# A change to a kernel

A Trainium2 kernel in raw Bass. Each change is traced through the code before it is run; then its result is given, and at the end why.

## The inputs

From the reference program:

~~~python
D_MODEL = 2048
BATCH = 1
SEQ = 1024
DEPTH = 1
D_MIX = D_MODEL
HEAD_DIM = 64
RWKV_WIDTH = D_MIX // 2
RWKV_HEADS = RWKV_WIDTH // HEAD_DIM
DECAY_LORA = 64
ICLR_LORA = 64
ATTN_WIDTH = D_MIX - RWKV_WIDTH
ATTN_Q_HEADS = ATTN_WIDTH // HEAD_DIM
GQA_GROUP = 8
ATTN_KV_HEADS = ATTN_Q_HEADS // GQA_GROUP
KV_WIDTH = ATTN_KV_HEADS * HEAD_DIM
WINDOW = 128
BLOCK = 128
RMS_EPS = 1e-5
LNX_EPS = 64e-5
NEG_INF = -1e30
RWKV_COLS = 4 * RWKV_WIDTH + DECAY_LORA + ICLR_LORA
ATTN_COLS = 2 * ATTN_WIDTH + 2 * KV_WIDTH
IN_COLS = RWKV_COLS + ATTN_COLS
kernel_name = "hymba_rwkv7_swa_sink_alibi_block"
_drawn_inputs = setup_inputs
def setup_inputs(seed: int = 0) -> dict:
    key = jax.random.key(seed)
    ks = jax.random.split(key, 20)
    f32 = jnp.float32
    L = DEPTH
    x = jax.random.normal(ks[0], (BATCH, SEQ, D_MODEL), f32)
    norm_gain = 1.0 + 0.05 * jax.random.normal(ks[1], (L, D_MODEL), f32)
    w_in = jax.random.normal(ks[2], (L, D_MODEL, IN_COLS), f32) * D_MODEL ** -0.5
    mu_rwkv = jax.random.uniform(ks[3], (L, RWKV_COLS), f32)
    w0 = jax.random.uniform(ks[4], (L, RWKV_WIDTH), f32, minval=-4.0, maxval=1.0)
    w_up = jax.random.normal(ks[5], (L, DECAY_LORA, RWKV_WIDTH), f32) * 0.5 * DECAY_LORA ** -0.5
    a0 = 0.5 * jax.random.normal(ks[6], (L, RWKV_WIDTH), f32)
    a_up = jax.random.normal(ks[7], (L, ICLR_LORA, RWKV_WIDTH), f32) * 0.5 * ICLR_LORA ** -0.5
    k_k = 0.85 + 0.05 * jax.random.normal(ks[8], (L, RWKV_WIDTH), f32)
    k_a = 1.0 + 0.05 * jax.random.normal(ks[9], (L, RWKV_WIDTH), f32)
    r_k = -0.04 + 0.02 * jax.random.normal(ks[10], (L, RWKV_HEADS, HEAD_DIM), f32)
    lnx_gain = 1.0 + 0.05 * jax.random.normal(ks[11], (L, RWKV_WIDTH), f32)
    lnx_bias = 0.01 * jax.random.normal(ks[12], (L, RWKV_WIDTH), f32)
    attn_sinks = 0.5 * jax.random.normal(ks[13], (L, ATTN_Q_HEADS), f32)
    w_out = jax.random.normal(ks[14], (L, D_MIX, D_MODEL), f32) * D_MIX ** -0.5
    final_gain = 1.0 + 0.05 * jax.random.normal(ks[15], (D_MODEL,), f32)
    return {"x": x, "norm_gain": norm_gain, "w_in": w_in, "mu_rwkv": mu_rwkv, "w0": w0,
            "w_up": w_up, "a0": a0, "a_up": a_up, "k_k": k_k, "k_a": k_a, "r_k": r_k,
            "lnx_gain": lnx_gain, "lnx_bias": lnx_bias, "attn_sinks": attn_sinks,
            "w_out": w_out, "final_gain": final_gain}
def setup_inputs(seed=0):
    import zlib
    import numpy as np
    out = dict(_drawn_inputs(seed))
    spreads = {}
    factors = {'w_up': 4.345,
     'k_k': 32.098,
     'k_a': 3.496,
     'r_k': 4.218,
     'lnx_gain': 3.563,
     'lnx_bias': 26.272,
     'attn_sinks': 6.888}
    for name, (base, spread) in spreads.items():
        noise = np.random.default_rng([zlib.crc32(name.encode()), seed]).standard_normal(out[name].shape)
        drawn = base * np.exp(spread * noise) if base else spread * noise
        out[name] = __import__('jax').numpy.asarray(drawn.astype(out[name].dtype))
    for name, factor in factors.items():
        out[name] = (out[name] * factor).astype(out[name].dtype)
    return out
~~~

## The kernel

This version passes the check below. Parts that the changes do not touch are left out, as marked.

~~~python
import math
from contextlib import ExitStack
import concourse.bass as bass
import numpy as np
from concourse import mybir
from concourse.bass import ds
F32 = mybir.dt.float32
F32R = mybir.dt.float32r
U8 = mybir.dt.uint8
ALU = mybir.AluOpType
ACT = mybir.ActivationFunctionType
AX = mybir.AxisListType.X
P = 128
T = 1024
D = 2048
KC = D // P
HD = 64
# ... lines 18 to 26 left out
BT = 128
NB = T // BT
NC_ = T // C
SUB = 16
HALF = T // 2
# ... lines 32 to 46 left out
def constants():
# ... lines 48 to 53 left out
    s, u = r % C, np.arange(C)[None, :]
    t["amask"] = np.concatenate([s <= u, s < u, s < u, s <= u], axis=1)
    for m in (16, 32):
        t[f"m{m}"] = (r // (2 * m) == c // (2 * m)) & (r % (2 * m) >= m) & (c % (2 * m) < m)
    key = np.arange(2 * BT)[None, :]
    d = BT + r - key
    t["dist"] = np.where((d >= 0) & (d < BT), d, 1e33)
    t["head_of"] = (r // HD == np.arange(2)[None, :])
    return np.concatenate([t[n].astype(np.float32) for n in CONSTS], axis=1)
def after(n, per, k):
    return n * per + k
def stage_a(nc, io, scr, pc_all, consts):
# ... lines 66 to 73 stand in the diff
        w_hi = [sb(f"w_hi{i}", [P, KH * P], F32R) for i in range(2)]
        w_lo = [sb(f"w_lo{i}", [P, KH * P], F32R) for i in range(2)]
        rms = sb("rms", [P, T])
        keep = sb("keep", [P, T], U8)
        lora = sb("lora", [P, T])
        raw = sb("raw", [P, T + 1])
        r = sb("r", [P, T])
        k = sb("k", [P, T])
        v = sb("v", [P, T])
        g = sb("g", [P, T])
        s1 = sb("s1", [P, T])
        s2 = sb("s2", [P, T])
# ... lines 86 to 92 left out
        inv2 = sb("inv2", [P, 2 * NB])
        eps = sb("eps", [P, 1])
        cst = consts
# ... lines 96 to 98 left out
        psum = ctx.enter_context(nc.psum_tensor("psum_a", [P, 8, HALF], F32))
# ... lines 100 to 144 left out
        with nc.Block() as block:
            @block.sync
            def _(sp):
                def load_half(t, half, first):
                    if not first:
                        if half == 0:
                            sp.wait_ge(w_ready[1], t)
                        else:
                            sp.wait_ge(w_ready[0], t + 1)
                    elif half == 1:
                        sp.wait_ge(w_ready[0], 1)
                    sp.dma_start(w_raw[:], io["w_in"][ds(t, 1), half].rearrange("a p n -> (a p) n")
                                 ).then_inc(w_landed, 16)
                sp.dma_start(par1[:], io["par1"]).then_inc(par_landed, 16)
                sp.dma_start(cst[:], io["consts"]).then_inc(par_landed, 16)
                sp.dma_start(par[:], io["par"]).then_inc(par_landed, 16)
                load_half(0, 0, True)
                for c in range(KC):
                    if c == 2:
                        load_half(0, 1, True)
                    if c >= 4:
                        sp.wait_ge(x_ready, c - 3)
                        sp.wait_ge(x_squared, c - 3)
                    sp.dma_start(x_in[c % 4][:], io["x_t"][c]).then_inc(x_landed[c % 4], 16)
                with sp.Fori(1, TILES) as t:
# ... lines 170 to 172 left out
            def _(pool):
                def store(n, name, src):
                    pool.wait_ge(made[name], after(n, 1, 1))
                    pool.sem_inc(stores_begun, 1)
                    if name in ("K", "B", "R", "KK"):
                        dst = scr["KB" if name in ("K", "B") else "QR"]
                        dst = dst[:, :, ds(n, 1)].rearrange("b p j s t -> p (b j) s t")
                        src = src[:].rearrange("p (b s t) -> p b s t", b=NB, s=2)
                        dst = dst[:, :, 0:4:3, :] if name in ("K", "R") else dst[:, :, 1:3, :]
                    else:
                        dst = scr[name][:, :, ds(n, 1)].rearrange("b p j t -> p (b j) t")
                        src = src.rearrange("p (b t) -> p b t", b=NB)
                    if name in ("K", "R"):
                        for c in range(2):
                            pool.dma_start(dst[:, :, c], src[:, :, c]).then_inc(stored[name], 16)
                    else:
                        if name in ("KK", "B"):
                            dst = dst.rearrange("p b s t -> p b (s t)")
                            src = src.rearrange("p b s t -> p b (s t)")
                        pool.dma_start(dst, src).then_inc(stored[name], 16)
                def pair(n, first):
# ... lines 194 to 196 left out
                    pool.dma_start(lora_up[:], io["lora_up"][ds(n, 1)].rearrange("a p n -> (a p) n")
# ... lines 198 to 208 left out
                for i in range(2):
                    pool.wait_ge(kv_made, i + 1)
                    pool.dma_start(scr["KVA"][i], raw[:, 1:T + 1]).then_inc(kv_stored, 16)
# ... lines 212 to 219 left out
            def _(act):
                def high_half(t, half, first=False):
                    act.wait_ge(w_landed, 32 * t + 16 * (half + 1))
                    if not first:
                        act.wait_ge(w_used[half], t)
                    nc.scalar.activation(w_hi[half][:], w_raw[:], ACT.Copy).then_inc(w_high[half], 1)
                def p(n, name):
                    return par[:, ds(n, 1), PAR.index(name)]
                act.wait_ge(par_landed, 48)
                high_half(0, 0, True)
                for c in range(KC):
                    if c == 2:
                        high_half(0, 1, True)
# ... lines 233 to 236 left out
                    nc.scalar.activation(x_hi[:, c], x_in[c % 4][:], ACT.Copy,
                                         scale=par1[:, c:c + 1]).then_inc(x_high, 1)
                high_half(1, 0)
                high_half(1, 1)
# ... lines 241 to 244 left out
                high_half(2, 0)
                high_half(2, 1)
                def pair(n, first):
                    t = TP * n + PRO
                    high_half(t, 0)
                    high_half(t, 1)
# ... lines 251 to 260 left out
                    high_half(t + 1, 0)
# ... lines 262 to 265 left out
                    high_half(t + 1, 1)
                    high_half(t + 2, 0)
                    high_half(t + 2, 1)
# ... lines 269 to 271 left out
                    for i in (3, 4):
                        high_half(t + i, 0)
                        high_half(t + i, 1)
# ... lines 275 to 277 left out
                    high_half(t + 5, 0)
                    high_half(t + 5, 1)
# ... lines 280 to 285 left out
            def _(dve):
# ... lines 287 to 291 left out
                def low_half(t, half):
                    dve.wait_ge(w_high[half], t + 1)
                    nc.vector.tensor_tensor(w_lo[half][:], w_raw[:], w_hi[half][:].bitcast(F32),
                                            ALU.subtract).then_inc(w_ready[half], 1)
                def p(n, name):
                    return par[:, ds(n, 1), PAR.index(name)]
                def read_tile(t, dst, scale=None):
                    dve.wait_ge(tile_done, t + 1)
                    src = banks(2 * _parity(t))
                    if scale is None:
                        ins = nc.vector.tensor_tensor(dst, src, rms[:], ALU.mult)
                    else:
                        ins = nc.vector.scalar_tensor_tensor(dst, src, scale, rms[:], ALU.mult, ALU.mult)
# ... lines 305 to 312 left out
                def shift(dst, mu):
                    then(nc.vector.tensor_tensor(dst, raw[:, 0:T], raw[:, 1:T + 1], ALU.subtract))
# ... lines 315 to 321 left out
                low_half(0, 0)
                dve.wait_ge(par_landed, 48)
                for c in range(KC):
                    if c == 2:
                        low_half(0, 1)
                    dve.wait_ge(x_high, c + 1)
                    nc.vector.scalar_tensor_tensor(x_lo[:, c], x_in[c % 4][:], par1[:, c:c + 1],
                                                   x_hi[:, c].bitcast(F32), ALU.mult, ALU.subtract
# ... lines 330 to 337 left out
                low_half(1, 0)
                low_half(1, 1)
# ... lines 340 to 343 left out
                low_half(2, 0)
                low_half(2, 1)
# ... lines 346 to 348 left out
                def pair(n, first):
                    t = TP * n + PRO
                    low_half(t, 0)
                    low_half(t, 1)
# ... lines 353 to 370 left out
                    low_half(t + 1, 0)
                    low_half(t + 1, 1)
# ... lines 373 to 377 left out
                    low_half(t + 2, 0)
                    low_half(t + 2, 1)
# ... lines 380 to 386 left out
                    nc.vector.tensor_copy(pc_all[:, ds(n, 1)].rearrange("p a c -> p (a c)"),
# ... lines 388 to 392 left out
                    then(nc.vector.tensor_scalar(a[:], a[:], 1.0, p(n, "k_a"), ALU.subtract, ALU.mult))
# ... lines 394 to 396 left out
                    low_half(t + 3, 0)
# ... lines 398 to 403 left out
                    low_half(t + 3, 1)
# ... lines 405 to 410 left out
                    then(nc.vector.tensor_scalar(inv2[:], psum[:, 4, 0:2 * NB], 1e-24, None, ALU.max))
                    then(nc.vector.reciprocal(inv2[:], inv2[:]))
                    spread = grow[:].rearrange("p (b d) -> p b d", d=HD)
                    then(nc.vector.tensor_copy(spread, inv2[:].unsqueeze(2).broadcast_to([P, 2 * NB, HD])))
                    dve.sem_inc(inv_ready, 1)
                    low_half(t + 4, 0)
                    low_half(t + 4, 1)
# ... lines 418 to 422 left out
                    low_half(t + 5, 0)
# ... lines 424 to 440 left out
                    low_half(t + 5, 1)
# ... lines 442 to 460 left out
            def _(pe):
                def project(t, parity, pace=False, reuse=True):
                    if reuse:
                        pe.wait_ge(tile_read, t - 1)
                    for half in range(2):
                        pe.wait_ge(w_ready[half], t + 1)
                        for kk in range(KH):
# ... lines 468 to 470 left out
                            cols = slice(kk * P, (kk + 1) * P)
                            for wt, xt in ((w_hi, x_hi), (w_hi, x_lo), (w_lo, x_hi)):
                                for h in range(2):
                                    mm = nc.tensor.matmul(
                                        psum[:, 2 * parity + h], wt[half][:, cols],
                                        xt[:, c, h * HALF:(h + 1) * HALF],
# ... lines 477 to 481 left out
                def const(name):
                    return cst[:, slice(*CONSTS[name])]
                project(0, 0, pace=True, reuse=False)
                pe.wait_ge(x_summed, KC)
                for h in range(2):
                    mm = nc.tensor.matmul(psum[:, 4 + h], const("mean"), acc[:, h * HALF:(h + 1) * HALF],
# ... lines 488 to 491 left out
                def pair(n, first):
# ... lines 493 to 500 left out
                    for i in range(2):
                        rows = slice(i * LORA, (i + 1) * LORA)
                        for h in range(2):
                            mm = nc.tensor.matmul(psum[:, 4 + 2 * i + h], lora_up[rows, :],
                                                  lora[rows, h * HALF:(h + 1) * HALF],
# ... lines 506 to 512 left out
                    for b_ in range(NB):
# ... lines 514 to 518 left out
                    for b_ in range(NB):
                        mm = nc.tensor.matmul(banks(4)[:, b_ * P:(b_ + 1) * P],
                                              grow[:, b_ * P:(b_ + 1) * P], const("ident"),
                                              start=True, stop=True)
                    mm.then_inc(norm_done, 1)
                    pe.wait_ge(rkr_ready, after(n, 1, 1))
                    pe.wait_ge(sigma_a, after(n, 1, 1))
                    for h in range(2):
                        mm = nc.tensor.matmul(psum[:, 6 + h], const("same_head"),
                                              s1[:, h * HALF:(h + 1) * HALF], start=True, stop=True)
                    mm.then_inc(bonus_done, 1)
                    project(t + 4, 1)
                    project(t + 5, 0)
# ... lines 532 to 538 stand in the diff
        def sem(name):
            return ctx.enter_context(nc.semaphore("b_" + name))
        kb = sb("kb", [P, PAIRS, 4 * C])
        qr = sb("qr", [P, PAIRS, 4 * C])
        qr_s = sb("qr_s", [P, PAIRS, 4 * C])
        vt = sb("vt", [P, PAIRS, BT])
        gs = sb("gs", [P, PAIRS, BT])
        bs = sb("bs", [P, PAIRS, BT])
        q = sb("q", [P, PAIRS, BT])
        sa = sb("sa", [P, PAIRS, BT])
        kw = sb("kw", [P, 2, 2 * BT])
        vw = sb("vw", [P, 2 * BT])
# ... lines 551 to 571 left out
        score = [sb(f"score{i}", [P, 4, 2 * BT]) for i in range(2)]
# ... lines 573 to 579 left out
        psum = ctx.enter_context(nc.psum_tensor("psum_b", [P, 8, HALF], F32))
        SCORE, PRODUCT, TURNED_P, U, F, ZY = (0, 1), (2, 3), (2, 3), 4, 5, (6, 7)
# ... lines 582 to 613 left out
        def const(name):
            return cst[:, slice(*CONSTS[name])]
        def many(ap, n):
            return ap.unsqueeze(1).broadcast_to([P, n, ap.shape[1]])
        def sides(c):
            u = C if c == 0 else 0
            return slice(u, u + C), slice(C - u, 2 * C - u)
# ... lines 621 to 625 left out
        def inversion_order():
            order = [("Y", 0), ("Y", 1)]
            for g in range(GROUPS):
                order += [("D", g), ("DT", g)]
                if g + 2 < GROUPS:
                    order.append(("Y", g + 2))
            order += [("Y2", 0), ("Y2", 1)]
            for g in range(GROUPS):
                order.append(("DT2", g))
                if g + 2 < GROUPS:
                    order.append(("Y2", g + 2))
# ... lines 637 to 646 left out
        with nc.Block() as block:
            def rounds(engine, round_, count=None):
                round_(0, 0, True, False)
                base = count[0] + count[1] if count else 0
                with engine.Fori(0, NB // 2 - 1) as m:
# ... lines 652 to 657 left out
                if count:
                    count[0], count[1] = base + (NB - 2) * count[2], 0
                round_(NB - 1, 1, False, True)
            @block.sync
            def _(sp):
                def load(n, name, dst, src):
                    sp.dma_start(dst, src).then_inc(landed[name], 16)
                def need(semaphore, value):
                    sp.wait_ge(semaphore, value)
                    sp.sem_inc(apart, 1)
                def whole(name, n):
                    return scr[name][ds(n, 1)].rearrange("a p j t -> (a p) j t")
                def whole4(name, n):
                    return scr[name][ds(n, 1)].rearrange("a p j s t -> (a p) j (s t)")
# ... lines 672 to 675 left out
                def load_attention(n, first=False):
                    load(n, "q", q[:], whole("Q", n))
                    if first:
                        window, cols = slice(0, BT), slice(BT, 2 * BT)
                    else:
                        window, cols = ds((n - 1) * BT, 2 * BT), slice(0, 2 * BT)
                    for i in range(2):
                        load(n, "kw", kw[i * HD:(i + 1) * HD, :, cols],
                             scr["KVA"][0, :, window].rearrange("(h d) t -> d h t", h=2))
                    load(n, "vw", vw[:, cols], scr["KVA"][1, :, window])
                def blocks_out(n, parity, first=False):
# ... lines 687 to 689 left out
                    for i in range(P // SUB):
                        rows = slice(i * SUB, (i + 1) * SUB)
                        sp.dma_start(scr["L"][i].rearrange("h s t -> s h t"),
# ... lines 693 to 696 left out
                    sp.dma_start(sub_l[:], scr["L"].rearrange("i h s t -> (i h) s t")).then_inc(l_in, 16)
                def blocks_back(n, first=False):
                    need(sub_done, after(n, 1, 1))
                    sp.dma_start(scr["X"].rearrange("i h a s t -> (i h) a s t"), sub_x[:]).then_inc(x_out, 16)
# ... lines 701 to 706 left out
                    for i in range(P // SUB):
                        rows = slice(i * SUB, (i + 1) * SUB)
                        sp.dma_start(x16[rows, :, :, i * SUB:(i + 1) * SUB].rearrange("s h a t -> s (h a) t"),
                                     scr["X"][i].rearrange("h a s t -> s (h a) t")).then_inc(x_in, 16)
# ... lines 711 to 729 left out
                sp.dma_start(sinks[:], io["sinks"]).then_inc(sinks_landed, 16)
# ... lines 731 to 735 left out
                rounds(sp, round_)
            @block.gpsimd
            def _(pool):
# ... lines 739 to 743 left out
                def inverses(n, first=False):
# ... lines 745 to 749 left out
                    for s in range(SUB - 1):
# ... lines 751 to 756 left out
                        then(nc.gpsimd.tensor_tensor(rows, rows, t, ALU.subtract))
# ... lines 758 to 768 left out
                def round_(n, parity, first, last):
# ... lines 770 to 778 left out
                    for c in range(2):
# ... lines 780 to 785 left out
                        pc = pc_all[:, :, ds(2 * n + c, 1)]
                        for i in range(2):
                            half = slice(i * HD, (i + 1) * HD)
                            then(nc.gpsimd.tensor_tensor(state_d[half], state[half, :, i],
                                                         pc[half].broadcast_to([HD, PAIRS, HD]), ALU.mult))
                        pool.sem_inc(decayed, 1)
                    if not last:
                        inverses(n + 1)
                then(nc.gpsimd.memset(sub_ident[:], 0.0))
                then(nc.gpsimd.affine_select(sub_ident[:], sub_ident[:], pattern=[[1, SUB], [-1, SUB]],
                                             compare_op=ALU.not_equal, fill=1.0, base=0,
                                             channel_multiplier=0))
                then(nc.gpsimd.memset(sub_x[:], 0.0))
                then(nc.gpsimd.memset(state[:], 0.0))
                then(nc.gpsimd.memset(x16[:], 0.0))
                pool.sem_inc(inited, 1)
# ... lines 802 to 807 stand in the diff
                    return nc.scalar.activation(dst, src, ACT.Copy, scale=scale)
                def exponentials(n, first, i):
                    lo = BT if first else 0
                    act.wait_ge(negmax, after(n, 4, i + 1))
                    for hh in range(4):
                        at = 4 * i + hh
                        s = score[i % 2][:, hh, lo:]
                        nc.scalar.activation(s, s, ACT.Exp, bias=top[:, 1, at:at + 1],
                                             accum_out=top[:, 2, at:at + 1])
                    heads = slice(4 * i, 4 * i + 4)
                    nc.scalar.activation(top[:, 3, heads], part[:, heads], ACT.Exp).then_inc(p_ready, 1)
                def turned_p(n, first, i):
# ... lines 820 to 823 left out
                def mix_out(n, group):
                    return scr["MIX"][ds(n, 1), :, group * PAIRS:(group + 1) * PAIRS].rearrange(
# ... lines 826 to 841 left out
                def rows_out(n, c):
                    _, vs = sides(c)
                    for i in range(2):
                        act.wait_ge(y_full, after(n, 4, 2 * c + i + 1))
                        src = psum[vs, ZY[i]].rearrange("p (h d) -> p h d", d=HD)
                        copy(y[vs, 8 * i:8 * i + 8], src).then_inc(y_read, 1)
# ... lines 848 to 886 left out
                squares(NB)
                roots(NB)
                act.wait_ge(mix_ready, NB)
                act.dma_start(mix_out(NB - 1, 0), mix[:]).then_inc(mix_stored, 16)
                act.wait_ge(mix_stored, 16 * (NB + 1))
                act.wait_ge(mixa_stored, 16 * NB)
            @block.vector
            def _(dve):
# ... lines 895 to 912 left out
                def gated(n):
# ... lines 914 to 916 left out
                    for i in range(2):
                        dve.wait_ge(yt_full, after(n - 1, 2, i + 1))
                        js = slice(4 * i, 4 * i + 4)
                        then(nc.vector.tensor_tensor(mix[:, js], psum[:, 4 + i].rearrange("p (j t) -> p j t", t=BT),
# ... lines 921 to 924 left out
                def softmax_scores(n, first, i):
                    lo = BT if first else 0
                    w = 2 * BT - lo
                    for par_ in range(2):
                        dve.wait_ge(s_full, after(n, 8, 2 * i + par_ + 1))
                        for jj in range(2):
                            hh = 2 * par_ + jj
                            slope = 2.0 ** (-8.0 * (quad_head(i, hh) + 1) / HEADS)
                            src = psum[:, SCORE[par_], jj * w:(jj + 1) * w]
                            ins = nc.vector.scalar_tensor_tensor(
                                score[i % 2][:, hh, lo:], const("dist")[:, lo:], -slope, src,
# ... lines 936 to 938 left out
                    heads = slice(4 * i, 4 * i + 4)
                    then(nc.vector.tensor_reduce(top[:, 0, heads], score[i % 2][:, :, lo:], AX, ALU.max))
                    then(nc.vector.scalar_tensor_tensor(top[:, 1, heads], top[:, 0, heads], -1.0,
                                                        neg_sinks[:, heads], ALU.mult, ALU.min))
                    then(nc.vector.tensor_tensor(part[:, heads], top[:, 1, heads], neg_sinks[:, heads],
                                                 ALU.subtract))
                    dve.sem_inc(negmax, 1)
                def outputs(n, i):
                    heads = slice(4 * i, 4 * i + 4)
# ... lines 948 to 966 left out
                def level(n, i):
                    kind, g = ORDER[i]
                    hs = slice(4 * g, 4 * g + 4)
                    dve.wait_ge(lev_full, after(n, LEV, i + 1))
                    src = psum[:, lev_bank(i)].rearrange("p (h t) -> p h t", t=P)
                    if kind in ("Y", "Y2"):
                        mask = const("m16" if kind == "Y" else "m32")
                        ins = nc.vector.tensor_tensor(ym[:, hs], src, many(mask, 4), ALU.mult)
                    elif kind == "D":
                        ins = nc.vector.tensor_tensor(x32[:, hs], x16[:, hs, 0], src, ALU.subtract)
                    elif kind == "DT":
                        ins = nc.vector.tensor_tensor(xt[:, hs], x16[:, hs, 1], src, ALU.subtract)
                    else:
                        ins = nc.vector.tensor_tensor(xt[:, hs], xt[:, hs], src, ALU.subtract)
# ... lines 981 to 989 left out
                def new_state(n, c):
                    pc = pc_all[:, :, ds(2 * n + c, 1)]
# ... lines 992 to 996 left out
                    for i in range(2):
                        half = slice(i * HD, (i + 1) * HD)
# ... lines 999 to 1001 left out
                def round_(n, parity, first, last):
# ... lines 1003 to 1036 left out
                    for i in range(2):
                        js = slice(4 * i, 4 * i + 4)
                        dve.wait_ge(ot_full, after(n, 2, i + 1))
                        then(nc.vector.tensor_tensor(mix_a[:, js], psum[:, ZY[i]].rearrange("p (j t) -> p j t", t=BT),
# ... lines 1041 to 1051 left out
                mean(NB)
                variance(NB)
                deviation(NB)
                gated(NB)
            @block.tensor
            def _(pe):
                ident = const("ident")
                def turn(dst, src):
                    return nc.tensor.transpose(dst, src, ident)
# ... lines 1061 to 1075 left out
                def scores(n, first, i):
                    lo = BT if first else 0
                    w = 2 * BT - lo
                    if i >= 1:
                        pe.wait_ge(s_read, after(n, 4, i))
                    for par_ in range(2):
                        rows = slice(par_ * HD, (par_ + 1) * HD)
                        for jj in range(2):
                            j = 2 * i + jj
                            mm = nc.tensor.matmul(psum[:, SCORE[par_], jj * w:(jj + 1) * w], q[rows, j],
                                                  kw[rows, j // 4, lo:], start=True, stop=True)
                        mm.then_inc(s_full, 1)
                def turn_p(n, first, i, m):
# ... lines 1089 to 1092 left out
                    for hh in (2 * m, 2 * m + 1):
                        for wnd in ((1,) if first else (0, 1)):
                            mm = turn(psum[:, TURNED_P[m], at:at + P], score[i % 2][:, hh, wnd * BT:(wnd + 1) * BT])
# ... lines 1096 to 1112 left out
                def products(n, g):
# ... lines 1114 to 1119 left out
                    for jj in range(2):
                        j = 2 * g + jj
                        for c in range(2):
                            for par_ in range(2):
                                rows = slice(par_ * HD, (par_ + 1) * HD)
# ... lines 1125 to 1157 left out
                def z(n, c, am):
                    us, _ = sides(c)
                    cols = slice(c * P, (c + 1) * P)
# ... lines 1161 to 1189 left out
                def f(n, c):
                    if c == 1:
                        pe.wait_ge(o_read, after(n, 4, 2))
                    for i in range(2):
                        pe.wait_ge(u_read, after(n, 4, 2 * c + i + 1))
                        for hh in range(8):
                            h = 8 * i + hh
                            half = slice((h % 2) * HD, (h % 2 + 1) * HD)
# ... lines 1198 to 1210 left out
                def round_(n, parity, first, last):
# ... lines 1212 to 1229 left out
                    if not first:
                        turn(psum[:, TURNED_P[0], 0:P], vw[:, 0:BT])
                    turn(psum[:, TURNED_P[0], P:2 * P], vw[:, BT:]).then_inc(va_full, 1)
# ... lines 1233 to 1284 left out
                                      o[:, 2 * j:2 * j + 2].rearrange("p h d -> p (h d)"))
                        mm.then_inc(ot_full, 1)
                pe.wait_ge(inited, 2)
                for g in range(GROUPS):
                    products(0, g)
                rounds(pe, round_)
                pe.wait_ge(u_read, 4 * NB)
                pe.wait_ge(state_read, 2 * NB)
                turn_y(NB)
def stage_c(nc, io, scr, cst):
    with ExitStack() as ctx:
        def sb(name, shape, dt=F32):
# ... lines 1297 to 1303 stand in the diff
        w_hi = [sb(f"w_hi{i}", [P, KH * P], F32R) for i in range(2)]
        w_lo = [sb(f"w_lo{i}", [P, KH * P], F32R) for i in range(2)]
        x_in = sb("x_in", [P, HALF])
        xn = sb("xn", [P, KC, HALF])
        sq = sb("sq", [P, HALF])
        acc = sb("acc", [P, HALF])
        rms = sb("rms", [P, HALF])
        gain = sb("gain", [P, KC])
# ... lines 1312 to 1318 stand in the diff
        w_high = [sem(f"w_high{i}") for i in range(2)]
        w_ready = [sem(f"w_ready{i}") for i in range(2)]
        w_used = [sem(f"w_used{i}") for i in range(2)]
        x_landed = sem("x_landed")
        tile_done, tile_read = sem("tile_done"), sem("tile_read")
        squared, summed, gained = sem("squared"), sem("summed"), sem("gained")
        mean_done, rooted, rms_ready = sem("mean_done"), sem("rooted"), sem("rms_ready")
        scaled_pool, scaled_dve = sem("scaled_pool"), sem("scaled_dve")
        out_stored = [sem(f"out_stored{i}") for i in range(4)]
        inited = sem("inited")
        BY_DVE = (4, 10)
        GROUP = 2
        LAST = 2 * KC - 1
        with nc.Block() as block:
            @block.sync
            def _(sp):
                def load_half(s, t, half, first=False):
                    if not first:
                        sp.wait_ge(w_ready[half], s)
                    sp.dma_start(w_raw[half][:], io["w_out"][ds(t, 1), half].rearrange("a p n -> (a p) n")
                                 ).then_inc(w_landed[half], 16)
                def load_x(s, t, h, first=False):
                    if not first:
                        sp.wait_ge(tile_read, s)
# ... lines 1343 to 1364 stand in the diff
                        for half in range(2):
                            load_half(KC, 0, half)
                        load_x(KC, 0, 1)
                        first = 1
                    else:
                        for half in range(2):
                            load_half(1, 1, half)
                        load_mix_2(0)
                        load_mix_2(1)
                        load_x(1, 1, 0)
                        first = 2
                    with sp.Fori(first, KC) as t:
# ... lines 1377 to 1381 left out
                for t in range(0, KC, GROUP):
                    if t < BY_DVE[1]:
                        sp.wait_ge(scaled_dve, BY_DVE[0] + t // GROUP + 1)
                    else:
                        sp.wait_ge(scaled_pool, KC - BY_DVE[0] + (t - BY_DVE[1]) // GROUP + 1)
                    sp.dma_start(io["out"][t:t + GROUP, :, HALF:].rearrange("k p n -> p k n"),
                                 xn[:, t:t + GROUP]).then_inc(out_stored[3], 16)
                sp.wait_ge(out_stored[3], 16 * KC // GROUP)
            @block.scalar
            def _(act):
                def high_half(s, half, first=False):
                    act.wait_ge(w_landed[half], 16 * (s + 1))
                    if not first:
# ... lines 1395 to 1405 stand in the diff
                    if not first:
                        act.wait_ge(summed, s)
                    tile = xn[:, ds(t, 1)].rearrange("p a t -> p (a t)")
                    nc.scalar.activation(sq[:], tile, ACT.Square).then_inc(squared, 1)
                    act.wait_ge(squared, s + 1)
                    nc.scalar.activation(tile, tile, ACT.Copy, scale=gain[:, ds(t, 1)]).then_inc(gained, 1)
                def root(h):
                    act.wait_ge(mean_done, h + 1)
                    nc.scalar.activation(rms[:], psum[:, 4], ACT.Sqrt, bias=eps[:, 0:1]).then_inc(rooted, 1)
# ... lines 1415 to 1423 stand in the diff
                        high_half(s, 0)
                        high_half(s, 1)
                        square(s - 1, KC - 1)
                        root(0)
                    high_half(s + 1, 0)
                    high_half(s + 1, 1)
                    if h == 0:
                        mix_high_2(0)
                        mix_high_2(1)
                    square(s, 0, first=(h == 0))
                    with act.Fori(2, KC) as t:
                        high_half(s + t, 0)
                        high_half(s + t, 1)
                        if h == 0:
                            mix_high_2(t)
                        square(s + t - 1, t - 1)
                square(LAST, KC - 1)
                root(1)
            @block.vector
            def _(dve):
                def low_half(s, half):
                    dve.wait_ge(w_high[half], s + 1)
                    nc.vector.tensor_tensor(w_lo[half][:], w_raw[half][:], w_hi[half][:].bitcast(F32),
# ... lines 1447 to 1458 stand in the diff
                    if h == 1:
                        which = min(t, 2) if isinstance(t, int) else 2
                        dve.wait_ge(out_stored[which], 16 * (1, 1, KC - 2)[which])
                    nc.vector.tensor_tensor(xn[:, ds(t, 1)].rearrange("p a t -> p (a t)"), psum[:, bank],
                                            x_in[:], ALU.add).then_inc(tile_read, 1)
                def invert(h):
                    dve.wait_ge(rooted, h + 1)
# ... lines 1466 to 1474 stand in the diff
                        low_half(s, 0)
                        low_half(s, 1)
                        add(s - 1, KC - 1, 1, 0)
                        invert(0)
                        dve.wait_ge(rms_ready, 1)
                        dve.wait_ge(gained, KC)
                        for t in range(BY_DVE[0]):
                            nc.vector.tensor_tensor(xn[:, t], xn[:, t], rms[:], ALU.mult).then_inc(scaled_dve, 1)
                    low_half(s + 1, 0)
                    low_half(s + 1, 1)
                    if h == 0:
                        mix_low_2(0)
                        mix_low_2(1)
                    add(s, 0, 0, h)
                    if h == 1:
                        low_half(s + 2, 0)
                        low_half(s + 2, 1)
                        add(s + 1, 1, 1, h)
                        low_half(s + 3, 0)
                        low_half(s + 3, 1)
                        add(s + 2, 2, 0, h)
                    with dve.Fori(1 + h, KC // 2) as m:
                        for i in range(2):
                            low_half(s + 2 * m + i, 0)
                            low_half(s + 2 * m + i, 1)
# ... lines 1500 to 1506 left out
                for t in range(0, BY_DVE[1], GROUP):
                    group = xn[:, t:t + GROUP]
                    nc.vector.tensor_tensor(group, group, rms[:].unsqueeze(1).broadcast_to([P, GROUP, HALF]),
                                            ALU.mult).then_inc(scaled_dve, 1)
            @block.gpsimd
            def _(pool):
# ... lines 1513 to 1520 left out
                def scale(t, n=1):
                    group = xn[:, t:t + n]
                    nc.gpsimd.tensor_tensor(group, group, rms[:].unsqueeze(1).broadcast_to([P, n, HALF]),
                                            ALU.mult).then_inc(scaled_pool, 1)
                def store(t):
# ... lines 1526 to 1529 left out
                    pool.dma_start(io["out"][t, :, 0:HALF], xn[:, t]).then_inc(out_stored[min(t, 2)], 16)
# ... lines 1531 to 1548 left out
                pool.wait_ge(gained, 2 * KC)
                for t in range(BY_DVE[1], KC, GROUP):
                    scale(t, GROUP)
                for i, n in enumerate((1, 1, KC - 2)):
                    pool.wait_ge(out_stored[i], 16 * n)
            @block.tensor
            def _(pe):
                def project(s, bank, h, pace=False, between=None):
                    if between is not None or not pace:
                        pe.wait_ge(tile_read, s - 1)
                    for half in range(2):
                        pe.wait_ge(w_ready[half], s + 1)
# ... lines 1561 to 1567 stand in the diff
                                                      start=(c == 0 and wt is w_hi and mt is m_hi),
                                                      stop=(c == KC - 1 and wt is w_lo))
                        mm.then_inc(w_used[half], 1)
                        if half == 0 and between is not None:
                            between()
                    pe.wait_ge(w_used[1], s + 1)
                    pe.sem_inc(tile_done, 1)
                def mean(h):
                    pe.wait_ge(summed, (h + 1) * KC)
                    nc.tensor.matmul(psum[:, 4], cst[:, slice(*CONSTS["mean"])], acc[:],
                                     start=True, stop=True).then_inc(mean_done, 1)
                for h in range(2):
# ... lines 1580 to 1586 stand in the diff
                        project(s + 1, 1, 1)
                    with pe.Fori(1, KC // 2) as m:
                        project(s + 2 * m, 0, h)
                        project(s + 2 * m + 1, 1, h)
                mean(1)
SCRATCH = {
    "KB": (NB, P, PAIRS, 4, C), "QR": (NB, P, PAIRS, 4, C),
    "V": (NB, P, PAIRS, BT), "GS": (NB, P, PAIRS, BT), "BS": (NB, P, PAIRS, BT),
    "Q": (NB, P, PAIRS, BT), "SA": (NB, P, PAIRS, BT),
    "KVA": (2, P, T), "MIX": (NB, P, KC, BT),
    "L": (P // SUB, HEADS, SUB, SUB), "X": (P // SUB, HEADS, 2, SUB, SUB),
}
# ... lines 1599 to 1620 left out
        "x_t": x_t,
        "w_in": tiles(a["w_in"][0], starts),
        "w_out": tiles(a["w_out"][0], range(0, D, P)),
        "par": par,
        "par1": np.concatenate([channels(a["norm_gain"][0], KC), mu[3 * RW:3 * RW + 2 * LORA, None]], axis=1),
        "final_gain": channels(a["final_gain"], KC),
        "sinks": np.broadcast_to(a["attn_sinks"][0, quads], (P, HEADS)),
        "lora_up": lora_up,
        "consts": constants(),
    }
    return {n: np.ascontiguousarray(v) for n, v in out.items()}
def program(nc, io, scr):
# ... lines 1633 to 1640 stand in the diff
    from concourse.bass_utils import run_bass_kernel_spmd
    nc = bacc.Bacc("TRN2", target_bir_lowering=False, num_devices=1)
    arrays = {f"in_{name}": a for name, a in layout(inputs).items()}
    io = {name: nc.dram_tensor(f"in_{name}", arrays[f"in_{name}"].shape, F32, kind="ExternalInput").ap()
          for name in (n[3:] for n in arrays)}
    scr = {name: nc.dram_tensor(f"scratch_{name}", shape, F32).ap() for name, shape in SCRATCH.items()}
    io["out"] = nc.dram_tensor("out", (KC, P, T), F32, kind="ExternalOutput").ap()
    program(nc, io, scr)
    r = run_bass_kernel_spmd(nc, [arrays], core_ids=[0])
    return np.ascontiguousarray(np.asarray(r.results[0]["out"]).reshape(D, T).T)[None]
~~~

## The check

Each version is built for the chip and then run in the instruction-level simulator with its race detector on. The run must end, and the outputs must be finite and agree with the reference within bounds. A version can fail by a data race, a semaphore race, a deadlock, NaN or inf, wrong values, a read of memory that it has not written, or a refusal by the build. The simulator fills memory that was never written with NaN and refuses most reads of bytes that still belong to an earlier tile. The race detector takes semaphore waits and drains, with what follows from them, as order. Queue order serves between TensorE's matmuls and transposes, except in the row-tile case below; on another engine it does not order a compute instruction's write after an earlier compute instruction's read, whatever the distance. It also counts as data races, when nothing orders them, two engines on one PSUM bank and 32-partition quadrant, reads included; two matmuls from different row tiles of one tiling mode into one bank and quadrant; and two Pool instructions in which different Q7 cores both read or both write the same 16 partitions, the cores being counted from each operand's start partition. A wait on an engine's compute instruction covers its earlier compute instructions. Most reads of SBUF or PSUM bytes last written under another tensor's name are refused, padding included.

## Change 1, to the kernel above

~~~diff
--- before.py
+++ after.py
@@ -66,8 +66,10 @@
     with ExitStack() as ctx:
         def sb(name, shape, dt=F32):
             return ctx.enter_context(nc.sbuf_tensor("a_" + name, shape, dt))
+        semaphores = []
         def sem(name):
-            return ctx.enter_context(nc.semaphore(name))
+            semaphores.append(nc.alloc_semaphore(name))
+            return semaphores[-1]
         x_hi = sb("x_hi", [P, KC, T], F32R)
         x_lo = sb("x_lo", [P, KC, T], F32R)
         w_raw = sb("w_raw", [P, KH * P])
@@ -532,7 +534,8 @@
                 pair(0, True)
                 with pe.Fori(1, PAIRS) as n:
                     pair(n, False)
-def stage_b(nc, io, scr, pc_all, cst):
+        return semaphores
+def stage_b(nc, io, scr, pc_all, cst, used=()):
     with ExitStack() as ctx:
         def sb(name, shape, dt=F32):
             return ctx.enter_context(nc.sbuf_tensor("b_" + name, shape, dt))
@@ -802,6 +805,8 @@
                 inverses(0, True)
                 rounds(pool, round_, count)
                 head_norm(NB)
+                if used:
+                    nc.clear_and_free_semaphores(used)
             @block.scalar
             def _(act):
                 def copy(dst, src, scale=1.0):
@@ -1297,7 +1302,7 @@
             return ctx.enter_context(nc.sbuf_tensor("c_" + name, shape, dt))
         def sem(name):
             return ctx.enter_context(nc.semaphore("c_" + name))
-        m_in = [sb(f"m_in{i}", [P, HALF]) for i in range(4)]
+        m_in = sb("m_in", [P, HALF])
         m_hi = sb("m_hi", [P, 2, KC, HALF], F32R)
         m_lo = sb("m_lo", [P, 2, KC, HALF], F32R)
         w_raw = [sb(f"w_raw{i}", [P, KH * P]) for i in range(2)]
@@ -1312,7 +1317,7 @@
         eps = sb("eps", [P, 1])
         psum = ctx.enter_context(nc.psum_tensor("psum_c", [P, 8, HALF], F32))
         gain_landed = sem("gain_landed")
-        m_landed = [sem(f"m_landed{i}") for i in range(4)]
+        m_landed = [sem(f"m_landed{i}") for i in range(KC // 2)]
         m2_landed = sem("m2_landed")
         m_high, m_ready = sem("m_high"), sem("m_ready")
         w_landed = [sem(f"w_landed{i}") for i in range(2)]
@@ -1343,22 +1348,22 @@
                     sp.dma_start(x_in[:], io["x_t"][ds(t, 1), :, h * HALF:(h + 1) * HALF]
                                  .rearrange("a p n -> (a p) n")).then_inc(x_landed, 16)
                 def load_mix(i):
-                    if i >= 4:
-                        sp.wait_ge(m_ready, i - 3)
-                    src = scr["MIX"][0:NB // 2, :, i].rearrange("b p t -> p b t")
-                    sp.dma_start(m_in[i % 4][:].rearrange("p (b t) -> p b t", t=BT), src
-                                 ).then_inc(m_landed[i % 4], 16)
+                    for k in (2 * i, 2 * i + 1):
+                        src = scr["MIX"][0:NB // 2, :, k].rearrange("b p t -> p b t")
+                        sp.dma_start(xn[:, k].rearrange("p (b t) -> p b t", t=BT), src
+                                     ).then_inc(m_landed[i], 16)
                 sp.dma_start(gain[:], io["final_gain"]).then_inc(gain_landed, 16)
                 def load_mix_2(k):
-                    sp.wait_ge(m_ready, KC + k)
+                    if not isinstance(k, int) or k > 0:
+                        sp.wait_ge(m_ready, KC // 2 + k)
                     src = scr["MIX"][NB // 2:, :, ds(k, 1)].rearrange("b p c t -> p (b c) t")
-                    sp.dma_start(m_in[0][:].rearrange("p (b t) -> p b t", t=BT), src).then_inc(m2_landed, 16)
-                for i in range(4):
-                    load_mix(i)
+                    sp.dma_start(m_in[:].rearrange("p (b t) -> p b t", t=BT), src).then_inc(m2_landed, 16)
                 load_half(0, 0, 0, True)
-                for i in range(4, KC):
+                for i in range(3):
                     load_mix(i)
                 load_half(0, 0, 1, True)
+                for i in range(3, KC // 2):
+                    load_mix(i)
                 load_x(0, 0, 0, True)
                 for h in range(2):
                     if h == 1:
@@ -1395,11 +1400,12 @@
                         act.wait_ge(w_used[half], s)
                     nc.scalar.activation(w_hi[half][:], w_raw[half][:], ACT.Copy).then_inc(w_high[half], 1)
                 def mix_high(i):
-                    act.wait_ge(m_landed[i % 4], 16 * (i // 4 + 1))
-                    nc.scalar.activation(m_hi[:, 0, i], m_in[i % 4][:], ACT.Copy).then_inc(m_high, 1)
+                    act.wait_ge(m_landed[i], 32)
+                    two = slice(2 * i, 2 * i + 2)
+                    nc.scalar.activation(m_hi[:, 0, two], xn[:, two], ACT.Copy).then_inc(m_high, 1)
                 def mix_high_2(k):
                     act.wait_ge(m2_landed, 16 * (k + 1))
-                    nc.scalar.activation(m_hi[:, 1, ds(k, 1)].rearrange("p a t -> p (a t)"), m_in[0][:],
+                    nc.scalar.activation(m_hi[:, 1, ds(k, 1)].rearrange("p a t -> p (a t)"), m_in[:],
                                          ACT.Copy).then_inc(m_high, 1)
                 def square(s, t, first=False):
                     act.wait_ge(tile_read, s + 1)
@@ -1415,9 +1421,10 @@
                 act.wait_ge(inited, 1)
                 act.wait_ge(gain_landed, 16)
                 high_half(0, 0, True)
-                for i in range(KC):
+                for i in range(KC // 2):
+                    if i == 3:
+                        high_half(0, 1, True)
                     mix_high(i)
-                high_half(0, 1, True)
                 for h in range(2):
                     s = h * KC
                     if h == 1:
@@ -1447,12 +1454,13 @@
                                             ALU.subtract).then_inc(w_ready[half], 1)
                 def mix_low(i):
                     dve.wait_ge(m_high, i + 1)
-                    nc.vector.tensor_tensor(m_lo[:, 0, i], m_in[i % 4][:], m_hi[:, 0, i].bitcast(F32),
+                    two = slice(2 * i, 2 * i + 2)
+                    nc.vector.tensor_tensor(m_lo[:, 0, two], xn[:, two], m_hi[:, 0, two].bitcast(F32),
                                             ALU.subtract).then_inc(m_ready, 1)
                 def mix_low_2(k):
-                    dve.wait_ge(m_high, KC + k + 1)
+                    dve.wait_ge(m_high, KC // 2 + k + 1)
                     lo, hi = (m[:, 1, ds(k, 1)].rearrange("p a t -> p (a t)") for m in (m_lo, m_hi))
-                    nc.vector.tensor_tensor(lo, m_in[0][:], hi.bitcast(F32), ALU.subtract).then_inc(m_ready, 1)
+                    nc.vector.tensor_tensor(lo, m_in[:], hi.bitcast(F32), ALU.subtract).then_inc(m_ready, 1)
                 def add(s, t, bank, h):
                     dve.wait_ge(tile_done, s + 1)
                     dve.wait_ge(x_landed, 16 * (s + 1))
@@ -1466,9 +1474,10 @@
                     nc.vector.reciprocal(rms[:], rms[:]).then_inc(rms_ready, 1)
                 nc.vector.memset(eps[:], RMS_EPS).then_inc(inited, 1)
                 low_half(0, 0)
-                for i in range(KC):
+                for i in range(KC // 2):
+                    if i == 3:
+                        low_half(0, 1)
                     mix_low(i)
-                low_half(0, 1)
                 for h in range(2):
                     s = h * KC
                     if h == 1:
@@ -1561,7 +1570,7 @@
                         for kk in range(KH):
                             c = half * KH + kk
                             if pace:
-                                pe.wait_ge(m_ready, h * KC + c + 1)
+                                pe.wait_ge(m_ready, (c // 2 + 1) if h == 0 else KC // 2 + c + 1)
                             cols = slice(kk * P, (kk + 1) * P)
                             for wt, mt in ((w_hi, m_hi), (w_hi, m_lo), (w_lo, m_hi)):
                                 mm = nc.tensor.matmul(psum[:, bank], wt[half][:, cols], mt[:, h, c],
@@ -1580,7 +1589,6 @@
                     s = h * KC
                     if h == 0:
                         project(0, 0, 0, pace=True)
-                        pe.wait_ge(m_ready, KC)
                         project(1, 1, 0, pace=True)
                     else:
                         project(s, 0, 1, pace=True, between=lambda: mean(0))
@@ -1633,8 +1641,8 @@
     with ExitStack() as ctx:
         pc_all = ctx.enter_context(nc.sbuf_tensor("pc_all", [P, PAIRS, NC_], F32))
         cst = ctx.enter_context(nc.sbuf_tensor("cst", [P, CONST_COLS], F32))
-        stage_a(nc, io, scr, pc_all, cst)
-        stage_b(nc, io, scr, pc_all, cst)
+        used = stage_a(nc, io, scr, pc_all, cst)
+        stage_b(nc, io, scr, pc_all, cst, used)
         stage_c(nc, io, scr, cst)
 def kernel(**inputs):
     from concourse import bacc
~~~

### Trace

1. Hunks in order.
 - Stage A `sem`: `nc.alloc_semaphore(name)` into a list instead of the context manager.
 - End of stage A: `return semaphores`; `stage_b` takes `used=()`.
 - Stage B Pool, after `head_norm(NB)`: `nc.clear_and_free_semaphores(used)`.
 - Stage C: `m_in` becomes one [128, 512] buffer instead of four.
 - `m_landed`: 8 semaphores instead of 4.
 - SP: `load_mix(i)` loads two chunks into `xn[:, 2i]` and `xn[:, 2i+1]`; `load_mix_2` uses `m_in`, with waits on base KC//2; the order of first loads changes.
 - ACT: `mix_high` takes chunk pairs from `xn`; `mix_high_2` reads `m_in`; `high_half(0, 1)` moves to i == 3.
 - DVE: the same for `mix_low`, `mix_low_2` and `low_half(0, 1)`.
 - PE: the pace threshold changes, and `pe.wait_ge(m_ready, KC)` goes.
 - `program` passes `used` on.

2. Shapes of the new loads. `MIX` is (8, 128, 16, 128); `scr["MIX"][0:4, :, k]` rearranged is [128, 4, 128]. `xn[:, k]` is [128, 512], viewed as [128, 4, 128]. They match, both F32. The destination steps partitions in dim 0 only. k runs 0 to 15 over i = 0..7, so `xn` is filled exactly once.

3. Can the wait for a pair pass too early? Both DMAs of a pair add 16 to `m_landed[i]`, and `act.wait_ge(m_landed[i], 32)` asks for the full sum. The Trainium skill warns that shared semaphores mislead when an intermediate value is awaited, because one DMA's engines can fill in for the other's. No third DMA uses `m_landed[i]`, so 32 means both landed. That closes it.

4. ACT `mix_high(i)`: reads `xn[:, two]`, [128, 2, 512], and writes `m_hi[:, 0, two]`, same shape, adding one to `m_high`. DVE `mix_low(i)` waits `m_high >= i + 1` and reads `xn` and `m_hi`, both at partition 0, adding one to `m_ready`. DVE sees the DMA bytes through ACT's wait. After i = 7 both counters are 8. All operands are SBUF, at most 1024 elements per partition, with F32R written as before.

5. Second half counts. `mix_high_2(k)` takes `m_high` to 8 + k + 1; `mix_low_2(k)` waits `KC // 2 + k + 1`: 9 at k = 0, 16 at k = 7, 24 at k = 15. `m_ready` follows with the same values. PE pace with h = 1 waits `8 + c + 1`: 9 at c = 0, 24 at c = 15, meaning exactly that chunk c's low part is made. With h = 0 it waits `c // 2 + 1`: 1, 1, 2, ... 8, and chunk c belongs to pair c // 2. Every base agrees.

6. `m_in` reuse. Is the dropped wait at k = 0 needed? The first-half chunks no longer touch `m_in`, so nothing in stage C precedes that write. At k = 1 SP waits `m_ready >= 9`, which is `mix_low_2(0)`; that followed `m_high >= 9`, so both readers of `m_in` are done. For a loop variable, `not isinstance(k, int)` is true and the wait is emitted: at k = 15, 23, which is `mix_low_2(14)`. The same waits serialize the `m2_landed` increments, so `16 * (k + 1)` cannot be met by another load. Closed.

7. Does `add` overwrite an `xn` chunk still being read as mix? `add(0, 0, 0, 0)` writes `xn[:, 0]` after `dve.wait_ge(tile_done, 1)`. `project(0, 0, 0, pace=True)` waits `m_ready >= 8` at c = 15 before its last matmuls, and then `pe.wait_ge(w_used[1], s + 1)` precedes `sem_inc(tile_done)`. So `tile_done >= 1` implies all eight `mix_low` completed, hence all eight `mix_high` and all sixteen loads. The write-after-read on DVE itself is ordered by this chain, not by queue order. ACT's later `square` waits `tile_read`, and later chunks come after chunk 0's chain. The riskiest alias is held.

8. The removed `pe.wait_ge(m_ready, KC)` would now ask for 16, which stands for second-half work. Does its absence expose anything? Project 0 has already waited 8, and project 1 waits 1 to 8 again. All h = 0 chunks are therefore ready. For h = 1, project 16 waits up to 24 and `project(s + 1, 1, 1)` follows it.

9. Order for deadlock. SP issues w half 0, mix pairs 0 to 2, w half 1, pairs 3 to 7 and x, none with a wait on its first use. ACT: `high_half(0, 0)`, pairs 0 to 2, `high_half(0, 1)`, pairs 3 to 7. DVE mirrors this. PE half 0 needs `w_ready[0] >= 1` and `m_ready` up to 4; half 1 needs `w_ready[1] >= 1` and `m_ready` up to 8. None of this DVE work waits on PE. SP then does `load_half(1, 1, half)`, waiting `w_ready[half] >= 1`, then `load_mix_2(0)` and `load_mix_2(1)`, the latter at 9. ACT runs `high_half(1, ·)`, waiting `w_used >= 1` from project 0, then `mix_high_2(0)`; DVE then `mix_low_2(0)` gives 9. No cycle. In the loop the h = 0 pattern keeps its relative offsets; SP's body lies in left-out lines 1377 to 1381.

10. Stage A's semaphores. Could the clear on Pool race with a stage A wait or increment? It is Pool's last stage B instruction, after `head_norm(NB)`, which depends on final-round work flowing from SP, ACT, DVE and PE. Each engine's stage A waits precede its stage B work, and the end of stage A's block stands between. No stage B line names a stage A semaphore. Increments by stage A DMAs are awaited in stage A where printed; the tail at lines 212 to 219 is left out.

11. Are the freed numbers reused too soon? Stage C allocates after stage B's block has closed, so a reused number is cleared before any stage C wait. Engine functions traced after Pool's in stage B allocate no semaphores in the printed lines. The two stages now hold semaphores together; the skill gives 256 per NeuronCore. The printed names suggest well below that, but left-out declarations prevent an exact count. Stage A's names differ from the `b_` and `c_` ones.

12. Space: three [128, 512] F32 buffers go in stage C and none is added. Name ownership: `xn` is written by DMA under its own name before ACT reads it, and `m_in` likewise.

13. Weighing: the riskiest new access is `add` writing `xn` over the staged mix, closed by the pace wait reaching 8 before `tile_done`. What remains is the early semaphore clear and the total semaphore count, neither showing a fault on the printed lines. The forecast is a pass.

Verdict before the run: it passes the check (chance of passing: 82 in 100).

### Result

The version passed the check.

## Why change 1 passed

A near version failed with a semaphore race:

~~~text
SemaphoreRace: SP (I-2707) increments semaphore 100:b_landed_kb from 0 to 16 but is not ordered after Pool (I-2703), which cleared it: on hardware the increment may land before that and be discarded.
~~~

From that version to this one:

~~~diff
--- before.py
+++ after.py
@@ -535,6 +535,6 @@
                 with pe.Fori(1, PAIRS) as n:
                     pair(n, False)
-        nc.clear_and_free_semaphores(semaphores)
-def stage_b(nc, io, scr, pc_all, cst):
+        return semaphores
+def stage_b(nc, io, scr, pc_all, cst, used=()):
     with ExitStack() as ctx:
         def sb(name, shape, dt=F32):
@@ -806,4 +806,6 @@
                 rounds(pool, round_, count)
                 head_norm(NB)
+                if used:
+                    nc.clear_and_free_semaphores(used)
             @block.scalar
             def _(act):
@@ -1640,6 +1642,6 @@
         pc_all = ctx.enter_context(nc.sbuf_tensor("pc_all", [P, PAIRS, NC_], F32))
         cst = ctx.enter_context(nc.sbuf_tensor("cst", [P, CONST_COLS], F32))
-        stage_a(nc, io, scr, pc_all, cst)
-        stage_b(nc, io, scr, pc_all, cst)
+        used = stage_a(nc, io, scr, pc_all, cst)
+        stage_b(nc, io, scr, pc_all, cst, used)
         stage_c(nc, io, scr, cst)
 def kernel(**inputs):
~~~

The change could most easily have broken at the clearing of stage A's semaphores. The near version ran `nc.clear_and_free_semaphores(semaphores)` at the end of `stage_a`, so the freed numbers were available when `stage_b` allocated its own. One of them became `b_landed_kb`, semaphore 100. The message says SP's increment of it from 0 to 16 was not ordered after Pool's clear, and that on hardware the increment may land first and be discarded.

This version returns the list from `stage_a` and calls `nc.clear_and_free_semaphores(used)` on Pool after `head_norm(NB)`, inside stage B's block. While stage B allocates, stage A's numbers are still held, so no stage B semaphore can be one of those cleared. Any reuse falls to stage C, whose semaphores are allocated after that block has closed. The run reports no race there; that the block's end is what orders the clear before stage C is likely, since its code is not printed.

The other risk, staging the mix in `xn`, is held by `pe.wait_ge(m_ready, (c // 2 + 1) if h == 0 else KC // 2 + c + 1)`: 8 is reached at c = 14, before `sem_inc(tile_done, 1)` lets `add` overwrite `xn[:, 0]`.

The trace in hindsight. Step 11 decided it: numbers freed late can be reused only by stage C, after stage B's block. Step 7 rightly closed the `xn` overwrite. Step 12's count holds: four `m_in` buffers become one, so three go. Step 10 rested on the left-out tail of stage A and on the block's end; step 11 on undisclosed declarations for the semaphore total, and step 9 on SP's left-out loop body. The pass settles for this check the doubts over the clear, the total and the loop.

To carry over. When semaphores are cleared and freed between stages, check which later semaphores can take the freed numbers, and that every engine's first increment of them is ordered after the clear.
